# A change to a kernel

A Trainium2 kernel in raw Bass. Each change is traced through the code before it is run; then its result is given, and at the end why.

## The inputs

From the reference program:

~~~python
D_MODEL = 1024
BATCH = 1
SEQ = 1024
DEPTH = 2
DEC_BATCH = 8
DEC_SEQ = 1
PAST_LEN = 1024
PAGE_SIZE = 128
N_MIXERS = 2
N_ATTN_LAYERS = (DEPTH + N_MIXERS - 1) // N_MIXERS
N_RET_LAYERS = DEPTH // N_MIXERS
ATTN_HEAD_DIM = 64
ATTN_HEADS = D_MODEL // ATTN_HEAD_DIM
ATTN_KV_HEADS = 4
WINDOW = 128
ROPE_THETA = 10000.0
RET_KEY_DIM = 256
RET_HEADS = D_MODEL // RET_KEY_DIM
RET_VALUE_DIM = 2 * RET_KEY_DIM
RET_CHUNK = 128
D_FF = 256 * ((8 * D_MODEL // 3 + 255) // 256)
CONV_WIDTH = 3
LN_EPS = 1e-5
GN_EPS = 1e-5
DEEPNORM_ALPHA = (2.0 * DEPTH) ** 0.25
DEEPNORM_BETA = (8.0 * DEPTH) ** -0.25
kernel_name = 'swa_sink_retention_convffn_step'
_drawn_inputs = setup_inputs
def setup_inputs(seed: int = 0) -> dict:
    key = jax.random.key(seed)
    ks = jax.random.split(key, 20)
    def nrm(k, shape, scale):
        return jax.random.normal(k, shape, jnp.float32) * scale
    qkv_dim = (ATTN_HEADS + 2 * ATTN_KV_HEADS) * ATTN_HEAD_DIM
    ret_in_dim = 2 * RET_HEADS * RET_KEY_DIM + 2 * RET_HEADS * RET_VALUE_DIM
    return {
        'x_prompt': nrm(ks[0], (BATCH, SEQ, D_MODEL), 1.0),
        'x_sample': nrm(ks[1], (DEC_BATCH, DEC_SEQ, D_MODEL), 1.0),
        'cache_k_win': nrm(ks[2], (N_ATTN_LAYERS, DEC_BATCH, WINDOW, ATTN_KV_HEADS, ATTN_HEAD_DIM), 1.0),
        'cache_v_win': nrm(ks[3], (N_ATTN_LAYERS, DEC_BATCH, WINDOW, ATTN_KV_HEADS, ATTN_HEAD_DIM), 1.0),
        'state_ret': nrm(ks[4], (N_RET_LAYERS, DEC_BATCH, RET_HEADS, RET_KEY_DIM, RET_VALUE_DIM), 0.1),
        'state_conv': nrm(ks[5], (DEPTH, DEC_BATCH, CONV_WIDTH - 1, D_FF), 1.0),
        'attn_w_qkv': nrm(ks[6], (N_ATTN_LAYERS, D_MODEL, qkv_dim), D_MODEL ** -0.5),
        'attn_sinks': nrm(ks[7], (N_ATTN_LAYERS, ATTN_HEADS), 0.5),
        'attn_w_o': nrm(ks[8], (N_ATTN_LAYERS, ATTN_HEADS * ATTN_HEAD_DIM, D_MODEL), DEEPNORM_BETA * (ATTN_HEADS * ATTN_HEAD_DIM) ** -0.5),
        'ret_w_in': nrm(ks[9], (N_RET_LAYERS, D_MODEL, ret_in_dim), D_MODEL ** -0.5),
        'ret_w_o': nrm(ks[10], (N_RET_LAYERS, RET_HEADS * RET_VALUE_DIM, D_MODEL), DEEPNORM_BETA * (RET_HEADS * RET_VALUE_DIM) ** -0.5),
        'ffn_w_in': nrm(ks[11], (DEPTH, D_MODEL, 2 * D_FF), D_MODEL ** -0.5),
        'ffn_conv_w': nrm(ks[12], (DEPTH, CONV_WIDTH, D_FF), CONV_WIDTH ** -0.5),
        'ffn_conv_b': nrm(ks[13], (DEPTH, D_FF), 0.02),
        'ffn_w_out': nrm(ks[14], (DEPTH, D_FF, D_MODEL), DEEPNORM_BETA * D_FF ** -0.5),
        'ln_mix_g': 1.0 + nrm(ks[15], (DEPTH, D_MODEL), 0.02),
        'ln_mix_b': nrm(ks[16], (DEPTH, D_MODEL), 0.02),
        'ln_ffn_g': 1.0 + nrm(ks[17], (DEPTH, D_MODEL), 0.02),
        'ln_ffn_b': nrm(ks[18], (DEPTH, D_MODEL), 0.02),
    }
def setup_inputs(seed=0):
    import zlib
    import numpy as np
    out = dict(_drawn_inputs(seed))
    spreads = {}
    factors = {'attn_sinks': 46.471, 'ffn_conv_b': 8.0}
    for name, (base, spread) in spreads.items():
        noise = np.random.default_rng([zlib.crc32(name.encode()), seed]).standard_normal(out[name].shape)
        drawn = base * np.exp(spread * noise) if base else spread * noise
        out[name] = __import__('jax').numpy.asarray(drawn.astype(out[name].dtype))
    for name, factor in factors.items():
        out[name] = (out[name] * factor).astype(out[name].dtype)
    return out
~~~

## The kernel

This version passes the check below. Parts that the changes do not touch are left out, as marked.

~~~python
import math
import numpy as np
import concourse.bass as bass
from concourse import mybir
from contextlib import ExitStack
F32 = mybir.dt.float32
F32R = mybir.dt.float32r
ALU = mybir.AluOpType
ACT = mybir.ActivationFunctionType
AXX = mybir.AxisListType.X
P = 128
D = 1024
# ... lines 13 to 15 left out
KT = D // P
NCH = 3
CH = TOK // NCH
HD = 64
NG = 4
GH = 4
W = 128
NB = SEQ // W
RH = 4
RK = 256
# ... lines 26 to 39 left out
NI = RH * NB
BATCH = 3
LN_0MIX, LN_0FFN, LN_1MIX, LN_1FFN = range(4)
def columns(c):
    return slice(c * CH, (c + 1) * CH)
# ... lines 45 to 152 left out
    bank, before, held = {}, {}, {}
# ... lines 154 to 173 left out
        bank[key] = b
        before[key] = held.get(b)
# ... lines 176 to 212 left out
RET_SEMS = ("m_in dec_in cq0 cq1 cv cg0 cg1 turned q_hi q_lo v_hi v_lo k_hi k_lo inner inn i_hi i_lo kv state out_ "
            "s_hi s_lo stats small root ga back ob ob_hi ob_lo oh_out ol_out st_in0 st_in1 st_out0 st_out1 decay outer "
            "x_in x_ing masks rows x_part x_sum xv xv_out vb x_o x_stats x_small x_root x_ga x_back xo xo_hi xo_lo xoh_out xol_out "
            "s_out oin0 oin1 oin2 oin3 oin4 oin5").split()
def after(eng, sem, value):
    if value > 0:
        eng.wait_ge(sem, value)
# ... lines 220 to 223 left out
def last_columns(half):
    part = slice(half * CH // 2, (half + 1) * CH // 2)
    return slice(2 * CH + part.start, 2 * CH + part.stop), part
def att_bank(g, q):
    if q < 8 or (g == NG - 1 and q < 16):
        return q % 2
    return (0, 1, 5)[q % 3] if g == NG - 1 else (0, 1, 3, 4)[q % 4]
# ... lines 231 to 236 stand in the diff
    pass
def build(nc, A):
    ctx = ExitStack()
    with ctx:
        K = Kit()
        K.A = A
# ... lines 243 to 249 stand in the diff
                size = 4 * math.prod(shape[1:])
                t = nc.alloc_sbuf_tensor_at(name, shape, dt, offset=here[0], align_bytes=32)
                here[0] += (size + 31) // 32 * 32
                assert here[0] <= TOP, (name, here[0])
                return t
            return sb
        sb = place(BASE)
        K.raw = sb("raw", [P, RAW, SLAB])
        K.wh = sb("wh", [P, 6, SLAB], F32R)
        K.wl = sb("wl", [P, 6, SLAB], F32R)
        K.xh = sb("xh", [P, KT, TOK], F32R)
        K.xl = sb("xl", [P, KT, TOK], F32R)
        K.y = sb("y", [P, KT, TOK])
        K.ident = sb("ident", [P, P])
        K.ones = sb("ones", [P, P])
        K.gbs = sb("gbs", [P, 4, 2, KT])
        K.eps = sb("eps", [P, 1])
        K.warm = sb("warm", [P, 1])
        K.taps = sb("taps", [P, FT * 4])
        K.past = sb("past", [P, FT, 2, NS])
        K.cout = sb("cout", [P, FT * 10])
        sb = place(REGION)
        K.ab = sb("f_ab", [P, 3, 2 + TOK])
        K.cv = sb("f_cv", [P, 3, CH])
        K.hh = sb("f_hh", [P, 2, 2, TOK], F32R)
        K.hl = sb("f_hl", [P, 2, 2, TOK], F32R)
        K.ms = sb("n_ms", [P, CH])
        K.sq = sb("n_sq", [P, KT, CH])
        sb = place(REGION)
        K.a_v = sb("a_v", [P, VR, HD])
        K.a_vf = sb("a_vf", [P, HD])
        K.a_vs = sb("a_vs", [NS, HD])
        K.a_qk = sb("a_qk", [P, 2, 384])
        K.a_prob = sb("a_prob", [P, 2, GH, 2 * W])
        K.a_st = sb("a_st", [P, 8, GH])
        K.a_pt = sb("a_pt", [P, 2, GH * W])
        K.a_oh = sb("a_oh", [P, 2, TOK], F32R)
        K.a_ol = sb("a_ol", [P, 2, TOK], F32R)
        K.a_sq = sb("a_sq", [HD, 5, NS])
        K.a_kc = sb("a_kc", [HD, NS, W])
        K.a_vc = sb("a_vc", [P, NS, HD])
        K.a_ss = sb("a_ss", [P, 32])
        K.a_new = sb("a_new", [32, NS + 1])
        K.a_of = sb("a_of", [P, 2, NS])
        K.a_sp = sb("a_sp", [32, W + 1])
        K.a_sst = sb("a_sst", [32, 8])
        K.a_spt = sb("a_spt", [P, 32])
        K.a_dg = sb("a_dg", [32, 32])
        K.a_pn = sb("a_pn", [NS, 32])
        K.mask = sb("mask", [P, 2 * W])
        K.sinkb = sb("sinkb", [P, NG * GH])
        K.sinkc = sb("sinkc", [32, NG])
        K.same = sb("same", [32, NS])
        sb("a_gap", [P, 1152])
        K.a_t1 = sb("a_t1", [P, 2, 320])
        K.a_t2 = sb("a_t2", [P, 2, 320])
        K.a_sm = sb("a_sm", [P, GH, 2 * W])
        K.a_qh = sb("a_qh", [P, 256], F32R)
        K.a_ql = sb("a_ql", [P, 256], F32R)
        K.a_kh = sb("a_kh", [P, KR * W], F32R)
        K.a_kl = sb("a_kl", [P, KR * W], F32R)
        K.cosT = sb("cosT", [P, NB + 1, 32])
        K.sinT = sb("sinT", [P, NB + 1, 32])
        sb = place(REGION)
        K.cosR = sb("cosR", [P, TOK])
        K.sinR = sb("sinR", [P, TOK])
        K.prod = sb("p_prod", [P, 4, CH])
        K.rot = sb("p_rot", [P, 2, 2, CH])
        K.plain = sb("p_plain", [P, 2, CH])
        K.obh = sb("r_obh", [P, 4, W], F32R)
        K.obl = sb("r_obl", [P, 4, W], F32R)
        K.ga = sb("r_ga", [P, RV])
        K.ob = K.ga[:, :].rearrange("p (a n) -> p a n", a=4)
        K.xv = sb("r_xv", [NS, RV])
        K.xu = sb("r_xu", [NS, RV])
        K.xo = sb("r_xo", [P, 4, NS])
        K.xoh = sb("r_xoh", [P, 4, NS], F32R)
        K.xol = sb("r_xol", [P, 4, NS], F32R)
        K.xs = sb("r_xs", [P, 2, NT, NS])
        K.st6 = sb("r_st6", [P, 6])
        K.st = sb("r_st", [P, 8])
        K.xst6 = sb("r_xst6", [NS, 6])
        K.xst = sb("r_xst", [NS, 8])
        K.dec = sb("r_dec", [P, 2, W + 5])
        K.state = sb("r_state", [P, 2, RV])
        K.s0 = sb("r_s0", [P, 2, 2, RV])
        K.vb = sb("r_vb", [P, RV])
        K.cxq = sb("r_cxq", [P, 2, 4, W])
        K.cxv = sb("r_cxv", [P, 4, W])
        K.cxg = sb("r_cxg", [P, 2, 4, W])
        K.kdh = sb("r_kdh", [P, RK], F32R)
        K.kdl = sb("r_kdl", [P, RK], F32R)
        K.inn = sb("r_inn", [P, W])
        K.ih = sb("r_ih", [P, W], F32R)
        K.il = sb("r_il", [P, W], F32R)
        K.qm = sb("r_qm", [P, 2, NS, NS])
        K.k16 = sb("r_k16", [P, 2, NS])
        K.m8 = sb("r_m8", [P, NS, NS])
# ... lines 348 to 358 stand in the diff
                sync_engine(sp, K)
            @block.tensor
            def _(pe):
                tensor_engine(pe, K)
            @block.scalar
            def _(act):
# ... lines 365 to 373 left out
def accumulate(pe, out, terms):
    n = len(terms)
    for k, (ah, al, bh, bl) in enumerate(terms):
        pe.matmul(out, ah, bh, start=(k == 0), stop=False)
        pe.matmul(out, ah, bl, start=False, stop=False)
        mm = pe.matmul(out, al, bh, start=False, stop=(k == n - 1))
    return mm
def tensor_engine(pe, K):
    S, T, R, bank = K.S, K.T, K.R, K.bank
    wh, wl, xh, xl, ident = K.wh, K.wl, K.xh, K.xl, K.ident
    def tile(s, k):
        kk = slice(k * P, (k + 1) * P)
# ... lines 386 to 390 left out
    def up_job(key, s, ch):
        free(key)
        c = columns(ch)
        accumulate(pe, bank[BANK[key]][:, 0:CH], [(*tile(s, k), xh[:, k, c], xl[:, k, c]) for k in range(KT)])\
            .then_inc(S["jobs"], 1)
    def up_half(key, s, ch, half):
# ... lines 397 to 399 left out
        for k in range(4 * half, 4 * half + 4):
# ... lines 401 to 403 left out
            mm = pe.matmul(out, al, xh[:, k, c], start=False, stop=(k == KT - 1))
        if half:
            mm.then_inc(S["jobs"], 1)
# ... lines 407 to 413 left out
    def var(u):
# ... lines 415 to 417 left out
        for k in range(2):
            mm = pe.matmul(b[:, 0:CH], K.ones[:, :], K.sq[:, k, :], start=(k == 0), stop=(k == 1))
        mm.then_inc(S["n_var"], 1)
# ... lines 421 to 428 left out
    def last_var(half):
        b, c = bank[LAST_BANK[half]], slice(half * CH // 2, (half + 1) * CH // 2)
        pe.wait_ge(S["n_sum2"], 12 + half)
        pe.wait_ge(S["n_inv"], 11)
        for k in range(2):
            mm = pe.matmul(b[:, c], K.ones[:, :], K.sq[:, k, c], start=(k == 0), stop=(k == 1))
        mm.then_inc(S["n_var"], 1)
    def attention(g):
# ... lines 437 to 441 left out
        def project(b):
# ... lines 443 to 452 left out
            t = slice(b * W, b * W + m)
            terms = []
            for k in range(KT):
                kk = slice(k * P, (k + 1) * P)
                terms.append((xh[:, k, t], xl[:, k, t], wh[:, 0:3, kk], wl[:, 0:3, kk]))
            accumulate(pe, o, terms).then_inc(S["jobs"], 1)
        def turn(b):
# ... lines 460 to 465 left out
            if b < NB:
                for j in range(3):
                    t = pe.transpose(bank[2][:, j * P:(j + 1) * P], K.a_qk[:, b % 2, j * P:(j + 1) * P], ident[:, :])
            else:
                for j in range(5):
                    t = pe.transpose(bank[2][0:HD, j * NS:(j + 1) * NS], K.a_qk[0:NS, b % 2, j * HD:(j + 1) * HD],
                                     ident[0:NS, 0:NS])
            t.then_inc(T["back"], 1)
        def scores(b):
# ... lines 475 to 482 left out
            for j in range(2):
                q = slice(W * j, W * j + W)
                for k0, at, n in pieces:
                    passes = ((K.a_qh, K.a_kh), (K.a_qh, K.a_kl), (K.a_ql, K.a_kh))
                    for n_pass, (qs, ks) in enumerate(passes):
                        for odd in range(2):
                            r = slice(HD * odd, HD * odd + HD)
                            mm = pe.matmul(bank[3 + odd][:, j * 256 + at:j * 256 + at + n], qs[r, q], ks[r, k0:k0 + n],
                                           start=(n_pass == 0), stop=(n_pass == 2))
            mm.then_inc(T["score"], 1)
        def turn_probs(b):
# ... lines 494 to 496 left out
            for t in range(0 if b else 1, 2):
                for h in range(GH):
                    mm = pe.transpose(bank[5 + t][:, h * W:(h + 1) * W], K.a_prob[:, b % 2, h, t * W:(t + 1) * W], ident[:, :])
            mm.then_inc(T["pt"], 1)
        def values(b):
# ... lines 502 to 505 left out
            for t in range(first, 2):
                for odd in range(2):
                    mm = pe.matmul(bank[7][HD * odd:HD * odd + HD, 0:2 * W], K.a_v[:, (b - 1 + t) % VR, :],
                                   K.a_pt[:, t, :].rearrange("p (j h n) -> p j h n", j=2, h=2)[:, :, odd, :],
                                   start=(t == first), stop=(t == 1))
            mm.then_inc(T["heads"], 1)
# ... lines 512 to 518 left out
        def sample_turn():
            pe.wait_ge(T["s_scc"], 3 * g + 3)
            pe.transpose(bank[2][0:32, 0:W], K.a_ss[:, :], ident[:, :])
            pe.matmul(bank[2][0:32, W:W + 1], ident[0:32, 0:32], K.a_new[:, NS:NS + 1], start=True, stop=True)\
                .then_inc(T["s_tr"], 1)
        def sample_turn_probs():
# ... lines 525 to 528 left out
            pe.transpose(bank[5][:, 0:32], K.a_sp[:, 0:W], ident[0:32, 0:32])
            pe.matmul(bank[6][0:NS, 0:32], K.same[:, :], K.a_dg[:, :], start=True, stop=True).then_inc(T["s_pt"], 1)
        def sample_values():
            pe.wait_ge(T["s_ptc"], 2 * g + 2)
            pe.matmul(bank[2][0:HD, 0:32], K.a_vs[:, :], K.a_pn[:, :], start=True, stop=False)
            for b in range(NS):
                mm = pe.matmul(bank[2][0:HD, b:32:NS], K.a_vc[:, b, :], K.a_spt[:, b:32:NS], start=False, stop=(b == NS - 1))
            mm.then_inc(T["s_o"], 1)
        def down(q0, q1):
            for q in range(q0, q1):
# ... lines 539 to 549 left out
                c, f = columns(ch), slice(ft * P, (ft + 1) * P)
                accumulate(pe, out, [(wh[:, 3 + k, f], wl[:, 3 + k, f], K.a_oh[:, k, c], K.a_ol[:, k, c]) for k in range(2)])\
# ... lines 552 to 595 left out
        for half in range(2):
# ... lines 597 to 619 left out
    def ffn_down(L, n):
# ... lines 621 to 624 left out
        for q in range(24):
# ... lines 626 to 628 left out
            c, f = columns(ch), slice(ft * P, (ft + 1) * P)
            accumulate(pe, bank[BANK[key]][:, 0:CH],
                       [(wh[:, SLOT[s + k], f], wl[:, SLOT[s + k], f], K.hh[:, n % 2, k, c], K.hl[:, n % 2, k, c])
                        for k in range(2)]).then_inc(S["jobs"], 1)
    def ffn_last(L, q):
# ... lines 634 to 642 left out
        c, f = columns(ch), slice(ft * P, (ft + 1) * P)
        s = f_down(L, n)
        accumulate(pe, bank[BANK[key]][:, 0:CH],
# ... lines 646 to 684 left out
    def ret_out(key):
# ... lines 686 to 697 left out
        for k in range(4):
            f = slice((2 * k + ft % 2) * P, (2 * k + ft % 2 + 1) * P)
            x = (4 * h + k) % KT
            terms.append((wh[:, SLOT[s], f], wl[:, SLOT[s], f], xh[:, x, c], xl[:, x, c]))
        accumulate(pe, out, terms).then_inc(S["jobs"], 1)
# ... lines 703 to 708 left out
    turned, inner_bank, kvB, uB, xB = bank[3], bank[4], bank[5], bank[6], bank[7]
    def turn(i):
        h, n = divmod(i, NB)
        pe.wait_ge(R[f"cq{i % 2}"], 16 * (i // 2) + 16)
        pe.wait_ge(R["cv"], 16 * i + 16)
        after(pe, R["ob"], i - 1)
        if n == 1:
            pe.wait_ge(R["xv"], h + 1)
        if n == 2 and h:
# ... lines 718 to 739 stand in the diff
        pe.wait_ge(R["v_lo"], i + 1)
        after(pe, R["state"], 2 * i + j)
        kk = slice(j * W, (j + 1) * W)
        accumulate(pe, kvB[:, :], [(K.kdh[:, kk], K.kdl[:, kk], K.vh[:, :], K.vl[:, :])]).then_inc(R["kv"], 1)
    def rows(h):
        pe.wait_ge(R["x_in"], 16 * h + 16)
        after(pe, R["ob"], NB * h)
        for j in range(4):
            mm = pe.transpose(turned[0:NS, j * W:(j + 1) * W], K.xs[:, h % 2, 4 + j, :], ident[:, :])
        mm.then_inc(R["rows"], 1)
    def output(i):
        n = i % NB
        pe.wait_ge(R["i_lo"], i + 1)
# ... lines 753 to 758 stand in the diff
    def sample_out(i):
        h, b = divmod(i, NB)
        pe.wait_ge(R["masks"], h + 1)
        pe.wait_ge(R["outer"], 2 * i + 2)
        if b == 0:
            after(pe, R["x_sum"], h)
        for half in range(2):
            c = slice(half * RV // 2, (half + 1) * RV // 2)
            for j in range(2):
                at = 32 * (2 * half + j)
                mm = pe.matmul(xB[at:at + NS, c], K.qm[:, j, b, :], K.s0[:, i % 2, j, c], start=(b == 0), stop=(b == NS - 1))
        mm.then_inc(R["x_o"], 1)
    def sample_back(h):
        pe.wait_ge(R["x_ga"], h + 1)
        pe.wait_ge(R["ob"], min(NB * (h + 1) + 1, NI))
        for j in range(4):
            mm = pe.transpose(turned[:, j * NS:(j + 1) * NS], K.xv[:, j * W:(j + 1) * W], ident[0:NS, 0:NS])
        mm.then_inc(R["x_back"], 1)
    def period(i):
        h, n = divmod(i, NB)
        live = i < NI
        if live:
            turn(i)
# ... lines 782 to 791 stand in the diff
            if n == 0:
                rows(h)
        fill(FILL[i][2])
        if live:
            output(i)
        if n == 1 and h:
# ... lines 798 to 811 left out
    for half in range(2):
        last_var(half)
def scalar_engine(act, K):
    A, S, T, R, bank = K.A, K.S, K.T, K.R, K.bank
    xh, y = K.xh, K.y
    split = [0]
    def split_hi(s):
# ... lines 819 to 822 left out
        act.activation(K.wh[:, SLOT[s], :], K.raw[:, s % RAW, :], ACT.Copy).then_inc(S["hi_done"], 1)
# ... lines 824 to 839 left out
    def normal(u, half):
        c, L = columns(u % NCH), u // NCH
        act.wait_ge(S["n_scaled"], 2 * u + half + 1)
        for k in range(4 * half, 4 * half + 4):
            a = act.activation(y[:, k, c], y[:, k, c], ACT.Identity, bias=K.gbs[:, L, 1, k:k + 1], scale=K.gbs[:, L, 0, k:k + 1])
        a.then_inc(S["n_x"], 1)
        if L < LN_1FFN:
            act.wait_ge(S["n_x"], 2 * u + half + 1)
            act.activation(xh[:, 4 * half:4 * half + 4, c], y[:, 4 * half:4 * half + 4, c], ACT.Copy).then_inc(S["n_hi"], 1)
# ... lines 849 to 857 left out
    def last_normal(half):
        c, _ = last_columns(half)
        for k in range(LAST_ACT[half]):
            if k % 4 == 0:
                act.wait_ge(S["n_scaled"], 22 + 2 * half + k // 4)
            a = act.activation(y[:, k, c], y[:, k, c], ACT.Identity, bias=K.gbs[:, LN_1FFN, 1, k:k + 1],
                               scale=K.gbs[:, LN_1FFN, 0, k:k + 1])
        a.then_inc(S["n_x"], 1)
    def x_hi(n):
        at, to = PIECES[n]
        act.wait_ge(S[f"x_in{n}"], 16)
        act.activation(xh[:, :, at:to], y[:, :, at:to], ACT.Copy).then_inc(S["x_hi"], 1)
    def attention(g):
        last = g == NG - 1
        def v_in(b):
            act.wait_ge(S["jobs"], J["qkv", g, b])
            if b < NB:
                after(act, T["heads"], NB * g + max(b - 4, 0))
                act.activation(K.a_v[:, b % VR, :], bank[b % 2][:, 320:384], ACT.Copy).then_inc(T["v_in"], 1)
            if b == NB - 1:
                after(act, T["kv_out"], 64 * g)
                act.activation(K.a_vf[:, :], bank[b % 2][:, 320:384], ACT.Copy).then_inc(T["v_fp"], 1)
            if b == NB:
                after(act, T["s_o"], g)
                act.activation(K.a_vs[:, :], bank[b % 2][0:NS, 320:384], ACT.Copy).then_inc(T["v_fp"], 1)
        def t_hi(b):
            act.wait_ge(T["back"], (NB + 1) * g + b + 1)
            if b < NB:
                after(act, T["score"], NB * g + b)
                act.activation(K.a_qh[:, :], bank[2][:, 0:256], ACT.Copy).then_inc(T["t_hi"], 1)
                act.activation(K.a_kh[:, b % KR * W:(b % KR + 1) * W], bank[2][:, 256:384], ACT.Copy).then_inc(T["t_hi"], 1)
# ... lines 889 to 897 left out
        def pt_in(b):
            act.wait_ge(T["pt"], NB * g + b + 1)
            after(act, T["heads"], NB * g + b)
            for t in range(0 if b else 1, 2):
                a = act.activation(K.a_pt[:, t, :], bank[5 + t][:, :], ACT.Copy)
            a.then_inc(T["pt_in"], 1)
        def heads_hi(b):
# ... lines 905 to 907 left out
            for h in range(2):
                r = slice(HD * h, HD * h + HD)
                a = act.activation(K.a_oh[r, :, b * W:(b + 1) * W],
                                   bank[7][r, 0:2 * W].rearrange("p (j n) -> p j n", j=2), ACT.Copy)
# ... lines 912 to 938 left out
        act.activation(K.a_sp[:, :], bank[2][0:32, 0:W + 1], ACT.Exp, bias=K.a_sst[:, 2:3], scale=HD ** -0.5,
# ... lines 940 to 946 left out
        act.activation(K.a_oh[:, :, SEQ:TOK], K.a_of[:, :, :], ACT.Copy).then_inc(T["s_oh"], 1)
# ... lines 948 to 952 left out
    def a_in(L, t, ch):
# ... lines 954 to 957 left out
        act.activation(K.ab[:, t % 3, 2 + ch * CH:2 + (ch + 1) * CH], bank[BANK["up", L, t, 0, ch]][:, 0:CH], ACT.Copy)\
# ... lines 959 to 963 left out
    def h_hi(L, t, ch):
# ... lines 965 to 969 left out
        act.activation(K.hh[:, t // 2 % 2, t % 2, columns(ch)], K.cv[:, cv_of(t, ch), :], ACT.Copy).then_inc(S["h_hi"], 1)
# ... lines 971 to 1029 left out
    def plain_out(h, j, ch):
# ... lines 1031 to 1034 left out
        act.activation(K.plain[:, n % 2, :], bank[BANK[key]][:, 0:CH], ACT.Copy if j < 8 else ACT.Silu).then_inc(S["plain"], 1)
# ... lines 1036 to 1062 left out
            project(0, j, ch)
            if ch == 2:
                split_upto(J["p", 0, j, ch])
    def values_hi(i):
        h = i // NB
        if i % NB == 0:
# ... lines 1069 to 1080 stand in the diff
    def gated_hi(i):
        act.wait_ge(R["ob"], i + 1)
        after(act, R["oh_out"], 16 * i)
        act.activation(K.obh[:, :, :], K.ob[:, :, :], ACT.Copy).then_inc(R["ob_hi"], 1)
        act.wait_ge(R["ob_hi"], i + 1)
        act.dma_start(o_rows(A["scr_oh"], i), K.obh[:, :, :].bitcast(F32)).then_inc(R["oh_out"], 16)
# ... lines 1087 to 1092 left out
    def decay(i):
        h = i // NB
        act.wait_ge(R[f"st_in{i % 2}"], 16 * (i // 2) + 16)
        act.activation(K.s0[:, i % 2, :, :], K.s0[:, i % 2, :, :], ACT.Copy, scale=K.dec[:, h % 2, W + 4:W + 5])\
            .then_inc(R["decay"], 1)
    def sample_rows(h):
        act.wait_ge(R["rows"], h + 1)
        act.activation(K.xv[:, :], bank[3][0:NS, :], ACT.Copy).then_inc(R["xv"], 1)
# ... lines 1101 to 1112 left out
    def sample_gated(h):
        rows = slice(4 * h, 4 * h + 4)
        act.wait_ge(R["xo"], h + 1)
        after(act, R["xoh_out"], 16 * h)
        act.activation(K.xoh[:, :, :], K.xo[:, :, :], ACT.Copy).then_inc(R["xo_hi"], 1)
# ... lines 1118 to 1121 left out
    def state_hi(i):
        act.wait_ge(R["state"], 2 * i + 2)
        act.wait_ge(R["out_"], i + 1)
        act.activation(K.sh[:, :, :], K.state[:, :, :], ACT.Copy).then_inc(R["s_hi"], 1)
# ... lines 1126 to 1132 left out
    def period(i):
        h, n = divmod(i, NB)
        live = i < NI
        if live:
            values_hi(i)
        fill(FILL[i][0])
        if live:
# ... lines 1140 to 1145 left out
        if live:
# ... lines 1147 to 1159 left out
        if live and n < NB - 1:
            state_hi(i)
        if live:
            heads_root(i)
        fill(FILL[i][3])
        if live and n == NB - 1:
# ... lines 1166 to 1170 left out
    act.activation(K.warm[:, :], K.eps[:, :], ACT.Copy)
# ... lines 1172 to 1191 left out
    for half in range(2):
        last_squares(half)
    normal(10, 0)
    for half in range(2):
        last_root(half)
        last_normal(half)
def vector_engine(dve, K):
    S, T, R, bank = K.S, K.T, K.R, K.bank
    xh, xl, y, ident = K.xh, K.xl, K.y, K.ident
    split = [0]
    def split_lo(s):
        dve.wait_ge(S["hi_done"], s + 1)
        dve.tensor_tensor(K.wl[:, SLOT[s], :], K.raw[:, s % RAW, :], K.wh[:, SLOT[s], :].bitcast(F32), ALU.subtract)\
# ... lines 1205 to 1210 left out
    def add(key):
# ... lines 1212 to 1219 left out
        if kind == "ao" and key[1] == 0 or kind == "dn" and key[2] == 0 or kind == "o" and key[1] == 0:
            dve.scalar_tensor_tensor(t, t, ALPHA, bank[b][:, 0:CH], ALU.mult, ALU.add).then_inc(S["yadd"], 1)
# ... lines 1222 to 1225 left out
    def centre(u):
        c = columns(u % NCH)
        dve.wait_ge(S["n_mean"], u + 1)
        dve.tensor_tensor(y[:, :, c], y[:, :, c], every(bank[ln_bank(u)[0]][:, 0:CH]), ALU.subtract).then_inc(S["n_cent"], 1)
# ... lines 1230 to 1239 left out
    def scale(u):
        b, c = bank[ln_bank(u)[1]], columns(u % NCH)
        dve.wait_ge(S["n_inv"], u + 1)
        for half in range(2):
            k = slice(4 * half, 4 * half + 4)
            dve.tensor_tensor(y[:, k, c], y[:, k, c], b[:, 0:CH].rearrange("p (a n) -> p a n", a=1).to_broadcast([P, 4, CH]),
                              ALU.mult).then_inc(S["n_scaled"], 1)
    def normal_lo(u):
        c = columns(u % NCH)
        for half in range(2):
            k = slice(4 * half, 4 * half + 4)
            dve.wait_ge(S["n_hi"], 2 * u + half + 1)
            dve.tensor_tensor(xl[:, k, c], y[:, k, c], xh[:, k, c].bitcast(F32), ALU.subtract).then_inc(S["n_lo"], 1)
    def x_lo(n):
        at, to = PIECES[n]
        dve.wait_ge(S["x_hi"], n + 1)
        dve.tensor_tensor(xl[:, :, at:to], y[:, :, at:to], xh[:, :, at:to].bitcast(F32), ALU.subtract).then_inc(S["x_lo"], 1)
    def attention(g):
        last = g == NG - 1
        def rope(b):
# ... lines 1260 to 1270 left out
            dve.tensor_tensor(a1, src, cs.to_broadcast([m, 5, 2, 32]), ALU.mult)
            dve.tensor_tensor(a2[:, :, 1, :], src[:, :, 0, :], sn.to_broadcast([m, 5, 32]), ALU.mult)
            dve.scalar_tensor_tensor(a2[:, :, 0, :], src[:, :, 1, :], -1.0, sn.to_broadcast([m, 5, 32]),
                                     ALU.mult, ALU.mult).then_inc(T["rope_t"], 1)
        def t_lo(b):
            if b < NB:
                dve.wait_ge(T["t_hi"], 2 * (NB * g + b) + 2)
                dve.tensor_tensor(K.a_ql[:, :], bank[2][:, 0:256], K.a_qh[:, :].bitcast(F32), ALU.subtract).then_inc(T["t_lo"], 1)
                kk = slice(b % KR * W, (b % KR + 1) * W)
                dve.tensor_tensor(K.a_kl[:, kk], bank[2][:, 256:384], K.a_kh[:, kk].bitcast(F32), ALU.subtract)\
# ... lines 1281 to 1285 left out
        def shift(b):
# ... lines 1287 to 1300 left out
            dve.tensor_scalar(st[:, 2, :], st[:, 1, :], -1.0, None, ALU.mult).then_inc(T["small"], 1)
            dve.tensor_tensor(st[:, 3, :], sk, st[:, 1, :], ALU.subtract).then_inc(T["small"], 1)
# ... lines 1303 to 1316 left out
        def sample_copy():
            dve.wait_ge(T["s_sc"], g + 1)
            dve.tensor_copy(K.a_ss[:, :], bank[3][:, 0:32]).then_inc(T["s_scc"], 1)
            dve.tensor_tensor(K.a_new[:, 0:NS], bank[4][0:32, 0:NS], K.same[:, :], ALU.mult).then_inc(T["s_scc"], 1)
            dve.wait_ge(T["s_scc"], 3 * g + 2)
            dve.reduce_sum(K.a_new[:, NS:NS + 1], K.a_new[:, 0:NS], AXX).then_inc(T["s_scc"], 1)
        def sample_shift():
# ... lines 1324 to 1327 left out
            dve.tensor_scalar(sst[:, 1:2], sst[:, 0:1], HD ** -0.5, skc, ALU.mult, ALU.max).then_inc(T["s_mx"], 1)
            dve.wait_ge(T["s_mx"], 3 * g + 1)
            dve.tensor_scalar(sst[:, 2:3], sst[:, 1:2], -1.0, None, ALU.mult).then_inc(T["s_mx"], 1)
            dve.tensor_tensor(sst[:, 3:4], skc, sst[:, 1:2], ALU.subtract).then_inc(T["s_mx"], 1)
        def sample_probs():
# ... lines 1333 to 1338 left out
            dve.tensor_scalar(K.a_sp[:, :], K.a_sp[:, :], sst[:, 7:8], None, ALU.mult).then_inc(T["dchain"], 1)
            dve.wait_ge(T["dchain"], 4 * g + 4)
            dve.tensor_scalar(K.a_dg[:, :], ident[0:32, 0:32], K.a_sp[:, W:W + 1], None, ALU.mult).then_inc(T["s_p"], 1)
# ... lines 1342 to 1345 left out
        def sample_heads_lo():
            dve.wait_ge(T["s_oh"], g + 1)
            dve.tensor_tensor(K.a_ol[:, :, SEQ:TOK], K.a_of[:, :, :], K.a_oh[:, :, SEQ:TOK].bitcast(F32), ALU.subtract)\
               .then_inc(T["s_ol"], 1)
        def sample_heads():
            dve.wait_ge(T["s_o"], g + 1)
            for h in range(2):
                dve.tensor_copy(K.a_of[HD * h:HD * h + HD, :, :],
                                bank[2][0:HD, 0:32].rearrange("p (j h b) -> p h j b", j=2, h=2)[:, h, :, :]).then_inc(T["s_of"], 1)
# ... lines 1355 to 1394 left out
        if last:
# ... lines 1396 to 1398 left out
            scale(0)
# ... lines 1400 to 1407 left out
    def conv(L, t, ch):
# ... lines 1409 to 1417 left out
        x = dve.tensor_scalar(v[:, 0:m], a[:, c0:c0 + m], tap(0), tap(3), ALU.mult, ALU.add)
        if m < CH:
            x = dve.tensor_scalar(v[:, m:CH], K.past[:, t, 0, :], tap(0), tap(3), ALU.mult, ALU.add)
        x.then_inc(S["conv"], 1)
        dve.wait_ge(S["conv"], 3 * i + 1)
        x = dve.scalar_tensor_tensor(v[:, 0:m], a[:, c0 + 1:c0 + 1 + m], tap(1), v[:, 0:m], ALU.mult, ALU.add)
        if m < CH:
            x = dve.scalar_tensor_tensor(v[:, m:CH], K.past[:, t, 1, :], tap(1), v[:, m:CH], ALU.mult, ALU.add)
        x.then_inc(S["conv"], 1)
        dve.wait_ge(S["conv"], 3 * i + 2)
        dve.scalar_tensor_tensor(v[:, :], a[:, c0 + 2:c0 + 2 + CH], tap(2), v[:, :], ALU.mult, ALU.add).then_inc(S["conv"], 1)
        if ch == NCH - 1:
            dve.tensor_copy(K.cout[:, 10 * t:10 * t + 10], a[:, SEQ:TOK + 2]).then_inc(S["keep"], 1)
    def gate(L, t, ch):
# ... lines 1432 to 1435 left out
        dve.tensor_tensor(v, v, bank[BANK["up", L, t, 1, ch]][:, 0:CH], ALU.mult).then_inc(S["gate"], 1)
# ... lines 1437 to 1445 left out
    def ffn(L, u):
        dve.wait_ge(S["f_in"], 32 * (L + 1))
        inverse_root(u + 1)
        scale(u + 1)
# ... lines 1450 to 1458 left out
        scale(u + 2)
# ... lines 1460 to 1488 left out
    def last_chunks(key, u):
# ... lines 1490 to 1498 left out
        scale(u)
# ... lines 1500 to 1509 left out
    def rotate(n):
# ... lines 1511 to 1515 left out
        for m, (x, t) in enumerate(((even, K.cosR), (odd, K.sinR), (odd, K.cosR), (even, K.sinR))):
            dve.tensor_tensor(K.prod[:, m, :], x, t[:, c], ALU.mult).then_inc(S["prod"], 1)
# ... lines 1518 to 1522 left out
    def ret_batch(u):
# ... lines 1524 to 1526 left out
        scale(u + 1)
# ... lines 1528 to 1533 left out
        scale(u + 2)
# ... lines 1535 to 1539 left out
        split_upto(J["p", 0, 4, 2])
        for j, ch in jobs[15:]:
            if ch == 2:
                split_upto(J["p", 0, j, ch])
    def rows(i):
        h = i // NB
# ... lines 1546 to 1558 stand in the diff
    def gated(i):
# ... lines 1560 to 1567 stand in the diff
        after(dve, R["s_lo"], rows_of_state(i))
        if n:
            dve.scalar_tensor_tensor(K.state[:, j, :], K.state[:, j, :], K.dec[:, h % 2, W + 3:W + 4], bank[5][:, :],
                                     ALU.mult, ALU.add).then_inc(R["state"], 1)
        else:
            after(dve, R["s_out"], 16 * h)
            dve.tensor_copy(K.state[:, j, :], bank[5][:, :]).then_inc(R["state"], 1)
    def outer(i):
        dve.wait_ge(R["decay"], i + 1)
        dve.wait_ge(R["vb"], 16 * i + 16)
        for j in range(2):
            dve.scalar_tensor_tensor(K.s0[:, i % 2, j, :], K.vb[:, :], K.k16[:, j, i % NB:i % NB + 1], K.s0[:, i % 2, j, :],
                                     ALU.mult, ALU.add).then_inc(R["outer"], 1)
    def masks(h):
# ... lines 1582 to 1585 left out
        for j in range(2):
            dve.tensor_tensor(K.qm[:, j, :, :], K.m8[:, :, :], K.xs[:, h % 2, j:j + 1, :].to_broadcast([P, NS, NS]), ALU.mult)
        dve.tensor_scalar(K.k16[:, :, :], K.xs[:, h % 2, 2:4, :], RK ** -0.5, None, ALU.mult).then_inc(R["masks"], 1)
        dve.wait_ge(R["masks"], h + 1)
    def norm(i):
        d = K.dec[:, i // NB % 2, :]
# ... lines 1592 to 1596 left out
        dve.tensor_scalar(K.st[:, 2:3], K.st[:, 1:2], d[:, W + 1:W + 2], EPS, ALU.mult, ALU.add).then_inc(R["small"], 1)
    def norm_rest(i):
        d = K.dec[:, i // NB % 2, :]
# ... lines 1600 to 1602 left out
        dve.tensor_scalar(K.st[:, 5:6], K.st[:, 4:5], d[:, W + 2:W + 3], None, ALU.mult).then_inc(R["small"], 1)
# ... lines 1604 to 1606 left out
        dve.tensor_scalar(K.ga[:, :], bank[6][:, :], K.st[:, 0:1], K.st[:, 5:6], ALU.subtract, ALU.mult).then_inc(R["ga"], 1)
    def sample_norm(h):
        c0, c1 = slice(0, RV // 2), slice(RV // 2, RV)
# ... lines 1610 to 1623 left out
    def sample_norm_rest(h):
# ... lines 1625 to 1627 left out
        dve.tensor_scalar(K.xv[:, :], K.xu[:, :], K.xst[:, 0:1], K.xst[:, 4:5], ALU.subtract, ALU.mult)\
           .then_inc(R["x_ga"], 1)
    def sample_gated(h):
# ... lines 1631 to 1633 left out
        dve.tensor_tensor(K.xo[:, :, :], bank[3][:, 0:4 * NS].rearrange("p (a n) -> p a n", a=4), K.xs[:, h % 2, 8:12, :],
                          ALU.mult).then_inc(R["xo"], 1)
        dve.wait_ge(R["xo_hi"], h + 1)
        after(dve, R["xol_out"], 16 * h)
        dve.tensor_tensor(K.xol[:, :, :], K.xo[:, :, :], K.xoh[:, :, :].bitcast(F32), ALU.subtract).then_inc(R["xo_lo"], 1)
# ... lines 1639 to 1644 left out
    def period(i):
        h, n = divmod(i, NB)
        live = i < NI
        if live:
            rows(i)
        if n == 1 and live:
            masks(h)
        if n == 1 and h:
            sample_norm(h - 1)
# ... lines 1654 to 1663 stand in the diff
        fill(FILL[i][1])
        if live:
            update(i, 1)
        if FILL[i][1]:
            split_upto(J[FILL[i][1][-1]])
        if 1 <= i <= NI:
# ... lines 1670 to 1673 left out
        if live:
            norm(i)
        fill(FILL[i][3])
        if live:
# ... lines 1678 to 1699 left out
    for half in range(2):
        c, part = last_columns(half)
        mean = bank[ln_bank(11)[0]][:, part].rearrange("p (a n) -> p a n", a=1).to_broadcast([P, KT, CH // 2])
        dve.tensor_tensor(y[:, :, c], y[:, :, c], mean, ALU.subtract).then_inc(S["n_cent"], 1)
    dve.wait_ge(S["n_inv"], 11)
    c = columns(1)
    dve.tensor_tensor(y[:, 0:4, c], y[:, 0:4, c], r10.rearrange("p (a n) -> p a n", a=1).to_broadcast([P, 4, CH]), ALU.mult)\
       .then_inc(S["n_scaled"], 1)
    for half in range(2):
# ... lines 1709 to 1713 left out
    for half in range(2):
# ... lines 1715 to 1719 left out
        for k in (slice(0, 4), slice(4, 8)):
            dve.tensor_tensor(y[:, k, c], y[:, k, c], r.rearrange("p (a n) -> p a n", a=1).to_broadcast([P, 4, CH // 2]),
                              ALU.mult).then_inc(S["n_scaled"], 1)
def pool_engine(pool, K):
    S, T, R = K.S, K.T, K.R
    def split_lo(s):
        pool.wait_ge(S["hi_done"], s + 1)
        pool.tensor_tensor(K.wl[:, SLOT[s], :], K.raw[:, s % RAW, :], K.wh[:, SLOT[s], :].bitcast(F32), ALU.subtract)\
            .then_inc(S["lo_pool"], 1)
    def attention(g):
        def key(q):
            return "ao", g, q
        def add_rope(b):
# ... lines 1733 to 1739 left out
            def twice(t):
                return t[0:m, b % 2, 256:320].rearrange("m (a n) -> m a n", a=1).to_broadcast([m, 2, HD])
            pool.tensor_tensor(K.a_qk[0:m, b % 2, 256:384].rearrange("m (a n) -> m a n", a=2), twice(K.a_t1), twice(K.a_t2),
                               ALU.add).then_inc(T["qk"], 1)
        def probs(b):
            pool.wait_ge(T["inv"], NB * g + b + 1)
            k0 = 0 if b else W
            pool.tensor_tensor(K.a_prob[:, b % 2, :, k0:], K.a_prob[:, b % 2, :, k0:],
                               K.a_st[:, 7, :].rearrange("p (h a) -> p h a", a=1).to_broadcast([P, GH, 2 * W - k0]),
                               ALU.mult).then_inc(T["probs"], 1)
# ... lines 1750 to 1785 left out
    def h_lo(L, t, ch):
# ... lines 1787 to 1789 left out
        pool.tensor_tensor(K.hl[:, t // 2 % 2, t % 2, columns(ch)], v, k.bitcast(F32), ALU.subtract).then_inc(S["h_lo"], 1)
# ... lines 1791 to 1802 left out
    def rotate(n):
        pool.wait_ge(S["prod"], 4 * n + 4)
        after(pool, S[f"out_r{n % 2}"], 16 * (n // 2))
        pool.tensor_tensor(K.rot[:, n % 2, 0, :], K.prod[:, 0, :], K.prod[:, 1, :], ALU.subtract).then_inc(S["rot"], 1)
        pool.tensor_tensor(K.rot[:, n % 2, 1, :], K.prod[:, 2, :], K.prod[:, 3, :], ALU.add).then_inc(S["rot"], 1)
    rotated = [0]
    def fill(jobs):
        for key in jobs:
            if key[0] == "p" and key[2] in (1, 3):
                rotate(rotated[0])
# ... lines 1813 to 1819 stand in the diff
    def gated_lo(i):
        pool.wait_ge(R["ob_hi"], i + 1)
        after(pool, R["ol_out"], 16 * i)
        pool.tensor_tensor(K.obl[:, :, :], K.ob[:, :, :], K.obh[:, :, :].bitcast(F32), ALU.subtract).then_inc(R["ob_lo"], 1)
    def period(i):
# ... lines 1825 to 1858 left out
    for k in range(4, KT):
        pool.tensor_tensor(K.y[:, k, c], K.y[:, k, c], K.cv[:, 0, :], ALU.mult).then_inc(S["n_ps"], 1)
    for k in range(4, KT):
        pool.wait_ge(S["n_ps"], k - 3)
        x = pool.tensor_scalar(K.y[:, k, c], K.y[:, k, c], K.gbs[:, LN_1FFN, 0, k:k + 1], K.gbs[:, LN_1FFN, 1, k:k + 1],
                               ALU.mult, ALU.add)
    x.then_inc(S["n_px"], 1)
    for half in range(2):
        c, _ = last_columns(half)
        pool.wait_ge(S["n_scaled"], 23 + 2 * half)
        for k in range(LAST_ACT[half], KT):
            x = pool.tensor_scalar(K.y[:, k, c], K.y[:, k, c], K.gbs[:, LN_1FFN, 0, k:k + 1], K.gbs[:, LN_1FFN, 1, k:k + 1],
                                   ALU.mult, ALU.add)
# ... lines 1872 to 1875 left out
def sync_engine(sp, K):
    A, S, T, R = K.A, K.S, K.T, K.R
# ... lines 1878 to 1896 left out
        sp.dma_start(K.a_kc[:, :, :], kcg).then_inc(T["cache_in"], 16)
        sp.dma_start(K.a_vc[:, :, :], A["vcache"][g]).then_inc(T["cache_in"], 16)
    def chunk(h, part, n):
        return A["scr"][NT * h + 4 * part:NT * h + 4 * part + 4].rearrange("a p n -> p a n")[:, :, n * W:(n + 1) * W]
    def queries(i):
        h, n = divmod(i, NB)
# ... lines 1903 to 1909 stand in the diff
        h, n = divmod(i, NB)
        if n == 0:
            for e in range(2):
                sp.wait_ge(S[f"out_p{e}"], 16 * (12 * h + 6))
        after(sp, R["turned"], i)
        sp.dma_start(K.cxv[:, :, :], chunk(h, 1, n)).then_inc(R["cv"], 16)
# ... lines 1916 to 1918 left out
    def gates(i):
# ... lines 1920 to 1923 left out
        after(sp, R["ob"], i - 1)
        sp.dma_start(K.cxg[:, i % 2, :, :], chunk(h, 2, n)).then_inc(R[f"cg{i % 2}"], 16)
# ... lines 1926 to 1928 left out
    def decays(h):
        after(sp, R["ga"], NB * (h - 1))
        after(sp, R["decay"], NB * (h - 1))
        sp.dma_start(K.dec[:, h % 2, :], A["dec"][h]).then_inc(R["dec_in"], 16)
# ... lines 1933 to 1956 left out
    def period(i):
        h, n = divmod(i, NB)
        live = i < NI
# ... lines 1960 to 1965 left out
        if live:
# ... lines 1967 to 1996 left out
        if live:
# ... lines 1998 to 2005 left out
    def table(n, t, sem):
        sp.dma_start(t[tuple([slice(None)] * len(t.shape))], A[n]).then_inc(sem, 16)
    piece(0)
    slabs_to(3)
    sp.dma_start(K.ident[:, :], A["ident"]).then_inc(S["c_in"], 16)
# ... lines 2011 to 2049 left out
    for half in range(2):
        sp.wait_ge(S["n_x"], 19 + half)
        y_out(slice(4 * half, 4 * half + 4), columns(0))
    sp.wait_ge(S["n_x"], 21)
    y_out(slice(0, 4), columns(1))
    sp.wait_ge(S["n_px"], 1)
    y_out(slice(4, KT), columns(1))
    sp.wait_ge(S["n_x"], 22)
    y_out(slice(0, KT), last_columns(0)[0])
    sp.wait_ge(S["n_px"], 2)
    y_out(slice(LAST_ACT[1], KT), last_columns(1)[0])
    sp.wait_ge(S["n_x"], 23)
    y_out(slice(0, LAST_ACT[1]), last_columns(1)[0])
    sp.wait_ge(S["y_out"], 16 * 7)
    sp.wait_ge(T["win_out"], 32)
def tables():
    f = np.float32
    pos = np.concatenate([np.arange(SEQ), np.full(NS, SEQ)]).astype(f)
    half = HD // 2
# ... lines 2069 to 2074 left out
    angle = (f(1.0) / (f(10000.0) ** np.linspace(0.0, 1.0, RK // 2, dtype=f))).astype(f)
# ... lines 2076 to 2080 left out
    dec = np.zeros((RH, P, W + 5), f)
    for h in range(RH):
        lg = np.log1p(-(2.0 ** (-5.0 - h)))
        inner = np.exp(-lg * (i + 1.0))[:, None] * (i[:, None] <= i[None, :]) * RK ** -0.5
        dec[h, :, 0:W] = inner
        dec[h, :, W] = np.exp(lg * (W - 1.0 - i)) * RK ** -0.5
        dec[h, :, W + 1] = np.exp(2 * lg * (i + 1.0))
        dec[h, :, W + 2] = np.exp(lg * (i + 1.0))
        dec[h, :, W + 3] = np.exp(lg * W)
        dec[h, :, W + 4] = np.exp(lg)
    eye = np.eye(NS, dtype=f)
    return {
        "ident": np.eye(P, dtype=f), "ones": np.full((P, P), 1.0 / D, f),
        "cosT": by_block(ca), "sinT": by_block(sa), "mask": mask,
        "cosR": np.cos(angr).astype(f), "sinR": np.sin(angr).astype(f), "dec": dec,
# ... lines 2096 to 2179 left out
~~~

## The check

Each version is built for the chip and then run in the instruction-level simulator with its race detector on. The run must end, and the outputs must be finite and agree with the reference within bounds. A version can fail by a data race, a semaphore race, a deadlock, NaN or inf, wrong values, a read of memory that it has not written, or a refusal by the build. The simulator fills memory that was never written with NaN and refuses most reads of bytes that still belong to an earlier tile.

## Change 1, to the kernel above

~~~diff
--- before.py
+++ after.py
@@ -231,6 +231,10 @@
 def att_before(g, q):
     same = [r for r in range(q) if att_bank(g, r) == att_bank(g, q)]
     return same[-1] if same else None
+def halves(t):
+    return t.rearrange("p (j a n) -> p j a n", a=2, n=HD)
+def turned_halves(K):
+    return K.two[:, :, 0:RK].rearrange("p a (j n) -> p j a n", n=HD)
 PIECES = ((0, W), (W, 3 * W), (3 * W, 6 * W), (6 * W, TOK))
 KR, VR = 3, 6
 class Kit:
@@ -243,7 +247,10 @@
         K.S = {n: ctx.enter_context(nc.semaphore(n)) for n in SEMS}
         K.T = {n: ctx.enter_context(nc.semaphore("a_" + n)) for n in ATT_SEMS}
         K.R = {n: ctx.enter_context(nc.semaphore("r_" + n)) for n in RET_SEMS}
-        K.bank = [ctx.enter_context(nc.psum_tensor(f"bank{n}", [P, 512], F32)) for n in range(8)]
+        low = [ctx.enter_context(nc.psum_tensor(f"bank{n}", [P, 512], F32)) for n in range(3)]
+        K.two = ctx.enter_context(nc.psum_tensor("bank34", [P, 2, 512], F32))
+        high = [ctx.enter_context(nc.psum_tensor(f"bank{n}", [P, 512], F32)) for n in range(5, 8)]
+        K.bank = [*low, K.two[:, 0, :], K.two[:, 1, :], *high]
         def place(at):
             here = [at]
             def sb(name, shape, dt=F32):
@@ -348,11 +355,11 @@
         sb = place(BASE + 4 * SLAB * (RAW + 4))
         K.sh = sb("r_sh", [P, 2, RV], F32R)
         K.vh = sb("r_vh", [P, RV], F32R)
-        K.qkh = sb("r_qkh", [P, 4, W], F32R)
+        K.qkh = sb("r_qkh", [P, 2, W], F32R)
         sb = place(BASE + 4 * SLAB * (RAW + 6 + 4))
         K.sl = sb("r_sl", [P, 2, RV], F32R)
         K.vl = sb("r_vl", [P, RV], F32R)
-        K.qkl = sb("r_qkl", [P, 4, W], F32R)
+        K.qkl = sb("r_qkl", [P, 2, W], F32R)
         with nc.Block() as block:
             @block.sync
             def _(sp):
@@ -718,22 +725,26 @@
             pe.wait_ge(R["xo"], h)
         after(pe, R["inn"], i)
         for j in range(2):
-            pe.transpose(inner_bank[:, j * W:(j + 1) * W], K.cxq[:, i % 2, 2 + j, :], ident[:, :])
+            pe.transpose(turned[:, RK + j * W:RK + (j + 1) * W], K.cxq[:, i % 2, 2 + j, :], ident[:, :])
         for j in range(4):
-            mm = pe.transpose(turned[:, j * W:(j + 1) * W], K.cxv[:, j, :], ident[:, :])
+            for half in range(2):
+                r = slice(HD * half, HD * half + HD)
+                mm = pe.transpose(K.two[:, half, HD * j:HD * j + HD], K.cxv[r, j, :], ident[r, r])
         mm.then_inc(R["turned"], 1)
     def inner(i):
-        pe.wait_ge(R["q_lo"], i + 1)
         pe.wait_ge(R["k_lo"], i + 1)
-        accumulate(pe, inner_bank[:, 2 * W:3 * W],
-                   [(K.qkh[:, 2 + j, :], K.qkl[:, 2 + j, :], K.qkh[:, j, :], K.qkl[:, j, :]) for j in range(2)])\
-            .then_inc(R["inner"], 1)
+        for j in range(2):
+            mm = pe.matmul(inner_bank[:, 3 * W:4 * W], K.cxq[:, i % 2, 2 + j, :], K.cxq[:, i % 2, j, :],
+                           start=(j == 0), stop=(j == 1))
+        mm.then_inc(R["inner"], 1)
     def back(i):
         pe.wait_ge(R["ga"], i + 1)
         if i + 1 < NI:
-            pe.wait_ge(R["v_lo"], i + 2)
+            pe.wait_ge(R["inn"], i + 2)
         for j in range(4):
-            mm = pe.transpose(turned[:, j * W:(j + 1) * W], K.ga[:, j * W:(j + 1) * W], ident[:, :])
+            for half in range(2):
+                r = slice(HD * half, HD * half + HD)
+                mm = pe.transpose(K.two[:, half, HD * j:HD * j + HD], K.ga[r, j * W:(j + 1) * W], ident[r, r])
         mm.then_inc(R["back"], 1)
     def update(i, j):
         pe.wait_ge(R["k_lo"], i + 1)
@@ -753,6 +764,7 @@
         after(pe, R["ga"], i)
         terms = [(K.ih[:, :], K.il[:, :], K.vh[:, :], K.vl[:, :])]
         if n:
+            pe.wait_ge(R["q_lo"], i + 1)
             pe.wait_ge(R["s_lo"], rows_of_state(i))
             terms += [(K.qkh[:, j, :], K.qkl[:, j, :], K.sh[:, j, :], K.sl[:, j, :]) for j in range(2)]
         accumulate(pe, uB[:, :], terms).then_inc(R["out_"], 1)
@@ -782,10 +794,10 @@
         fill(FILL[i][0])
         if live:
             inner(i)
+        if live:
+            update(i, 0)
         if 1 <= i <= NI:
             back(i - 1)
-        if live:
-            update(i, 0)
         fill(FILL[i][1])
         if live:
             update(i, 1)
@@ -1069,12 +1081,12 @@
             act.wait_ge(R["dec_in"], 16 * h + 16)
         act.wait_ge(R["turned"], i + 1)
         after(act, R["out_"], i)
-        act.activation(K.vh[:, :], bank[3][:, :], ACT.Copy).then_inc(R["v_hi"], 1)
-        act.activation(K.kdh[:, :], bank[4][:, 0:RK], ACT.Copy, scale=K.dec[:, h % 2, W:W + 1]).then_inc(R["k_hi"], 1)
+        act.activation(halves(K.vh[:, :]), turned_halves(K), ACT.Copy).then_inc(R["v_hi"], 1)
+        act.activation(K.kdh[:, :], bank[3][:, RK:], ACT.Copy, scale=K.dec[:, h % 2, W:W + 1]).then_inc(R["k_hi"], 1)
     def queries_hi(i):
         act.wait_ge(R[f"cq{i % 2}"], 16 * (i // 2) + 16)
         after(act, R["out_"], i)
-        act.activation(K.qkh[:, :, :], K.cxq[:, i % 2, :, :], ACT.Copy).then_inc(R["q_hi"], 1)
+        act.activation(K.qkh[:, :, :], K.cxq[:, i % 2, 0:2, :], ACT.Copy).then_inc(R["q_hi"], 1)
     def inner_hi(i):
         act.wait_ge(R["inn"], i + 1)
         act.activation(K.ih[:, :], K.inn[:, :], ACT.Copy).then_inc(R["i_hi"], 1)
@@ -1546,13 +1558,14 @@
         if i % NB == 0:
             dve.wait_ge(R["dec_in"], 16 * h + 16)
         dve.wait_ge(R["v_hi"], i + 1)
-        dve.tensor_tensor(K.vl[:, :], bank[3][:, :], K.vh[:, :].bitcast(F32), ALU.subtract).then_inc(R["v_lo"], 1)
         dve.wait_ge(R["k_hi"], i + 1)
-        dve.scalar_tensor_tensor(K.kdl[:, :], bank[4][:, 0:RK], K.dec[:, h % 2, W:W + 1], K.kdh[:, :].bitcast(F32),
+        dve.tensor_tensor(halves(K.vl[:, :]), turned_halves(K), halves(K.vh[:, :].bitcast(F32)), ALU.subtract)\
+           .then_inc(R["v_lo"], 1)
+        dve.scalar_tensor_tensor(K.kdl[:, :], bank[3][:, RK:], K.dec[:, h % 2, W:W + 1], K.kdh[:, :].bitcast(F32),
                                  ALU.mult, ALU.subtract).then_inc(R["k_lo"], 1)
     def decayed(i):
         dve.wait_ge(R["inner"], i + 1)
-        dve.tensor_tensor(K.inn[:, :], bank[4][:, 2 * W:3 * W], K.dec[:, i // NB % 2, 0:W], ALU.mult).then_inc(R["inn"], 1)
+        dve.tensor_tensor(K.inn[:, :], bank[4][:, 3 * W:4 * W], K.dec[:, i // NB % 2, 0:W], ALU.mult).then_inc(R["inn"], 1)
     def inner_lo(i):
         dve.wait_ge(R["i_hi"], i + 1)
         dve.tensor_tensor(K.il[:, :], K.inn[:, :], K.ih[:, :].bitcast(F32), ALU.subtract).then_inc(R["i_lo"], 1)
@@ -1560,8 +1573,8 @@
         dve.wait_ge(R["back"], i + 1)
         dve.wait_ge(R[f"cg{i % 2}"], 16 * (i // 2) + 16)
         after(dve, R["ob_lo"], i)
-        dve.tensor_tensor(K.ob[:, :, :], bank[3][:, :].rearrange("p (a n) -> p a n", a=4), K.cxg[:, i % 2, :, :], ALU.mult)\
-           .then_inc(R["ob"], 1)
+        dve.tensor_tensor(halves(K.ga[:, :]), turned_halves(K),
+                          K.cxg[:, i % 2, :, :].rearrange("p j (a n) -> p j a n", a=2), ALU.mult).then_inc(R["ob"], 1)
     def update(i, j):
         h, n = divmod(i, NB)
         dve.wait_ge(R["kv"], 2 * i + j + 1)
@@ -1654,10 +1667,10 @@
         fill(FILL[i][0])
         if live:
             decayed(i)
+            update(i, 0)
         if 1 <= i <= NI:
             gated(i - 1)
         if live:
-            update(i, 0)
             inner_lo(i)
         if n == 1 and h:
             sample_norm_rest(h - 1)
@@ -1813,7 +1826,7 @@
                 rotated[0] += 1
     def queries_lo(i):
         pool.wait_ge(R["q_hi"], i + 1)
-        pool.tensor_tensor(K.qkl[:, :, :], K.cxq[:, i % 2, :, :], K.qkh[:, :, :].bitcast(F32), ALU.subtract).then_inc(R["q_lo"], 1)
+        pool.tensor_tensor(K.qkl[:, :, :], K.cxq[:, i % 2, 0:2, :], K.qkh[:, :, :].bitcast(F32), ALU.subtract).then_inc(R["q_lo"], 1)
     def state_lo(i):
         pool.wait_ge(R["s_hi"], rows_of_state(i) + 1)
         pool.tensor_tensor(K.sl[:, :, :], K.state[:, :, :], K.sh[:, :, :].bitcast(F32), ALU.subtract).then_inc(R["s_lo"], 1)
@@ -1903,7 +1916,7 @@
         if n == 0:
             for e in range(2):
                 sp.wait_ge(S[f"out_r{e}"], 16 * 3 * (h + 1))
-        after(sp, R["turned"], i - 1)
+        after(sp, R["inner"], i - 1)
         after(sp, R["q_lo"], i - 1)
         sp.dma_start(K.cxq[:, i % 2, :, :], chunk(h, 0, n)).then_inc(R[f"cq{i % 2}"], 16)
     def values(i):
~~~

### Trace

1. Hunks in order.
- Helpers `halves` and `turned_halves`.
- Banks 3 and 4 become one PSUM tensor `K.two` [P,2,512]; `bank[3]` and `bank[4]` are views of it.
- `qkh`, `qkl` shrink to [P,2,W].
- PE `turn`: k goes to bank 3 columns 256:512, v in 64-row halves to banks 3 and 4.
- `inner` is plain fp32 from `cxq` into bank 4 columns 384:512, without the `q_lo` wait.
- `back` is halved and waits `inn`.
- `output` waits `q_lo` only if `n`.
- `update(i, 0)` moves before `back`.
- ACT `values_hi` and `queries_hi`, DVE `rows`, `decayed`, `gated` and period order, Pool `queries_lo`, and the SP wait for `cxq` (`inner` for `turned`) follow.

2. Is the layout consistent? `two[:, half, 64j:64j+64]` takes `cxv[r, j, :]` ([64,128]) with `ident[r, r]` ([64,64]), giving [128,64]. For j=3, half=1 that is token by value column 448..511. `turned_halves` has shape [P,4,2,64], steps 64, 512, 1; `halves(vh)` maps j=3, a=1 to 3*128+64=448. They agree. In `back` the token is half*64+n, and `halves(K.ga)` writes ob column j*128+token, matched by `cxg` split a=2. Three free dimensions on DVE already occur in `rope` (`[m, 5, 2, 32]`). One PSUM operand and one SBUF operand are legal, and the Trainium skill (Advanced Engine Details) states that one instruction may read several PSUM banks.

3. Do row tiles collide in a bank? Rows 0:64 write only bank 3 and rows 64:128 only bank 4. The k transposes and `inner` use all 128 rows, so they share row groups with each half and are not a separate row tile running beside it. `scores` pairs `r` with `bank[3 + odd]` in the same way. `inner` is start j=0, stop j=1 with nothing between, so no transpose clears its bits midway.

4. Do engines collide in banks 3 and 4? ACT reads both for `vh`, then bank 3 for `kdh`. DVE now waits `v_hi` and `k_hi` before either read. `inner(i)` writes bank 4 after `k_lo` i+1, the increment of the later of the two in-order DVE reads. `decayed(i)` reads it. `back(i-1)` waits `inn` ≥ i+1; decayed follows both row reads on DVE, so banks 3 and 4 are free. `turn(i+1)` waits `ob` ≥ i and `inn` ≥ i+1, covering gated(i-1) and decayed(i). At i=0 nothing is pending within this loop. `back(31)` has no `inn` wait, but `ga` ≥ 32 comes after decayed(31) and gated(30) on DVE.

5. Sample rows: `rows(h)` follows PE's `v_lo` and `k_lo` waits and `ob` ≥ 8h, and turn at n=1 waits `xv`. `sample_back` needs `ob` ≥ min(8(h+1)+1, 32), and turn at n=2 waits `xo`. The wider bank 4 use matters only after the last `back`, where later jobs' waits (`ret_out`, `before`) are left out.

6. Does the new order deadlock? Period i on PE: turn, inner, update 0, back(i-1). On DVE: rows, decayed, update 0, gated(i-1). `kv` 2i+1 needs `state` ≥ 2i, from the previous DVE period. DVE `s_lo` comes from `state_hi` after `out_` ≥ i, also the previous period. back's `inn` i+1 comes from decayed(i), which needs inner(i), earlier on PE. No cycle.

7. Is `cxq` reloaded too early? Load i waits `inner` ≥ i-1 (inner(i-2), after turn(i-2) on in-order PE) and `q_lo` ≥ i-1, which covers ACT and Pool. The fp32 stationary k and moving q give [k token, q token], the same orientation as before. Closed.

8. The removed `q_lo` wait on PE. It made `out_` i+1 imply that Pool had finished reading `qkh` for i. Now `output(i)` waits `q_lo` only inside `if n:`. Take i=24 (n=0). ACT writes `qkh`, `q_hi`=25; Pool's `queries_lo(24)` reads `qkh` and writes `qkl`. PE's inner(24) and output(24) need neither, so `out_`=25 can come without `q_lo`=25.
Then `queries_hi(25)` waits only `cq1` and `after(act, R["out_"], 25)` before rewriting `qkh`. The `cq1` load for 25 waits `q_lo` ≥ 24, which is queries_lo(23). So neither direct wait covers Pool's read for 24.

9. Is there an indirect chain? The old PE order put back(24) after inner(25), which needed `q_lo` 26, so on ACT `queries_hi(25)` must precede `gated_hi(24)`; that gate cannot help. Before `queries_hi(25)`, ACT knows `ob` ≥ 24 from `gated_hi(23)`, hence DVE's `after(dve, R["ob_lo"], 23)`: gated_lo(22). By the same dependency, Pool's queries_lo(24) comes before gated_lo(23), so that count is one short. `inn` ≥ 25 and `i_lo` reach PE, DVE and ACT work, and no Pool work as late as queries_lo(24). The issuer of the `ol_out` DMA and the SP order are in left-out lines; one of them could carry Pool's progress across. No printed line does.
The same gap stands at i=0, 8, 16 and 24, each needing its own chain. For n≥1, `output` waits `q_lo` i+1 and closes it.

10. Other operands: `bank[3][:, RK:]` is 256 columns, matching `kdh`. `output` reads `qkh[:, j, :]` only for j below 2. The three PSUM allocations total 3+2+3 banks. The SBUF areas only shrink.

11. Weighing: layout, bank ordering and the moved waits hold. The one access found open is ACT's rewrite of `qkh` after a chunk with n=0, against Pool's read of it. The forecast is a data race on `qkh`, with real doubt because left-out waits may order the pair.

Verdict before the run: it fails with a data race (chance of passing: 47 in 100).

### Result

The version passed the check. It also gave the right result on a Trainium2 chip.

## Why change 1 passed

A near version failed with a data race:

~~~text
PsumBankConflict: PSUM bank conflict (core 0): DVE READ(bank34) and the earlier Activation READ(bank34) both use PSUM bank 3, partitions 0-31, and nothing orders them: the earlier instruction is Activation instruction #850 and engine DVE is only synchronized with Activation instructions through #849.
Prior Instruction I-23099 : ACT Activation out=[dt.float32r@r_kdh_128_set:[[256, 128], [1, 256]]] in=[dt.float32@bank34_set+256:[[1024, 128], [1, 256]], 0, dt.float32@r_dec_121_set+128:[[266, 128], [1, 1]], 0] func=ActivationFunctionType.Copy  update:S[r_k_hi]++1
[cut]
~~~

From that version to this one:

~~~diff
--- before.py
+++ after.py
@@ -1559,7 +1559,7 @@
             dve.wait_ge(R["dec_in"], 16 * h + 16)
         dve.wait_ge(R["v_hi"], i + 1)
+        dve.wait_ge(R["k_hi"], i + 1)
         dve.tensor_tensor(halves(K.vl[:, :]), turned_halves(K), halves(K.vh[:, :].bitcast(F32)), ALU.subtract)\
            .then_inc(R["v_lo"], 1)
-        dve.wait_ge(R["k_hi"], i + 1)
         dve.scalar_tensor_tensor(K.kdl[:, :], bank[3][:, RK:], K.dec[:, h % 2, W:W + 1], K.kdh[:, :].bitcast(F32),
                                  ALU.mult, ALU.subtract).then_inc(R["k_lo"], 1)
~~~

The easiest place to break is `rows` on DVE. The change moves k out of bank 4, so `values_hi` on ACT reads bank 3 twice: `turned_halves(K)` for `K.vh`, then `bank[3][:, RK:]` for `K.kdh`. DVE's read for `K.vl` covers banks 3 and 4. It is at other columns than the k read, but the Trainium skill (PSUM) says collisions go by bank and quadrant, reads against reads included.

The near version waited only `v_hi` before that read. Its message names ACT instruction #850, writing `r_kdh` from `bank34_set+256` and incrementing `r_k_hi`, and says DVE was synchronized only through #849, likely the `K.vh` copy. The cut message does not print DVE's operand; the `K.vl` subtraction is the likely one, since the later `K.kdl` read already stood behind `k_hi`. Moving `dve.wait_ge(R["k_hi"], i + 1)` above the subtraction orders both ACT reads first.

Before the change, `K.vl` read bank 3 while `K.kdh` read bank 4, so the late wait was enough.

Afterwards `inner` waits `k_lo`, and `back(i - 1)` waits `inn` at i + 1 where `i < NI`, so PE rewrites these banks only after DVE has read them.

The trace in hindsight. Steps 8 and 9 went wrong as a verdict. Their observation stands: `pe.wait_ge(R["q_lo"], i + 1)` is now under `if n:`, so at n = 0 `out_` no longer carries Pool's read of `K.qkh`. The race was then inferred from "No printed line does", assuming that nothing else carries Pool's progress to ACT before `queries_hi(i + 1)`. The passing run reported no race there, so some order likely exists, but no printed line shows which.

The left-out issuer of the `ol_out` DMA, which step 9 names as a possible carrier, deserved more weight.

Step 4 noted that DVE "now waits `v_hi` and `k_hi` before either read", which is the real protection, but never named the pair it separates. Step 6 leaves Pool out of the `s_lo` path: DVE waits on it, and Pool's `state_lo` increments it after ACT's `state_hi`.

To carry over. When a change moves an operand into a PSUM bank that another engine also reads, check that each engine's first access to the bank waits for the other's last one, read against read and at disjoint columns too. A removed wait shows only a possible race until the other paths that carry the same progress have been examined.
